# A change to a kernel

A Trainium2 kernel in raw Bass for eight cores. Each change is traced through the code before it is run; then its result is given, and at the end why.

## The inputs

From the reference program:

~~~python
D_MODEL = 1024
BATCH = 8
SEQ = 2048
DEPTH = 2
SSM_WIDTH = D_MODEL // 2
SSM_GROUP = 16
SSM_GROUPS = SSM_WIDTH // SSM_GROUP
SSM_STATE = 64
DT_MIN = 1e-3
DT_MAX = 1e-1
CONV_WIDTH = D_MODEL // 2
CONV_KERNEL = 31
POOL_WIDTH = D_MODEL // 2
POOL_WINDOWS = (2, 4, 8, 16)
POOL_GROUP = POOL_WIDTH // len(POOL_WINDOWS)
N_BRANCHES = 3
IN_WIDTH = SSM_WIDTH + 2 * CONV_WIDTH + POOL_WIDTH + N_BRANCHES * D_MODEL
FFN_HIDDEN = ((8 * D_MODEL + 3 * 256 - 1) // (3 * 256)) * 256
EPS = 1e-6
kernel_name = 'hybrid_s5_conformer_pool_gated_block'
def setup_inputs(seed: int = 0) -> dict:
    key = jax.random.key(seed)
    ks = iter(jax.random.split(key, 40))
    f32 = jnp.float32
    def nrm(shape, scale):
        return jax.random.normal(next(ks), shape, f32) * scale
    L, D, G, N, P = DEPTH, D_MODEL, SSM_GROUPS, SSM_STATE, SSM_GROUP
    n_idx = jnp.arange(N, dtype=f32)
    inputs = {
        'x': nrm((BATCH, SEQ, D), 1.0),
        'norm1': 1.0 + nrm((L, D), 0.02),
        'w_in': nrm((L, D, IN_WIDTH), D ** -0.5),
        'b_gate': nrm((L, N_BRANCHES * D), 0.01),
        'ssm_a_re': -0.5 + nrm((L, G, N), 0.01),
        'ssm_a_im': math.pi * n_idx + nrm((L, G, N), 0.01),
        'ssm_log_dt': jax.random.uniform(next(ks), (L, G), f32,
                                         math.log(DT_MIN), math.log(DT_MAX)),
        'ssm_b_re': nrm((L, G, N, P), (2.0 * P) ** -0.5),
        'ssm_b_im': nrm((L, G, N, P), (2.0 * P) ** -0.5),
        'ssm_c_re': nrm((L, G, P, N), (2.0 * N) ** -0.5 * 4.0),
        'ssm_c_im': nrm((L, G, P, N), (2.0 * N) ** -0.5 * 4.0),
        'ssm_d': nrm((L, G, P), 1.0),
        'ssm_w_glu': nrm((L, SSM_WIDTH, SSM_WIDTH), SSM_WIDTH ** -0.5),
        'ssm_b_glu': nrm((L, SSM_WIDTH), 0.01),
        'ssm_w_proj': nrm((L, SSM_WIDTH, D), SSM_WIDTH ** -0.5),
        'conv_w_dw': nrm((L, CONV_KERNEL, 1, CONV_WIDTH), CONV_KERNEL ** -0.5),
        'conv_b_dw': nrm((L, CONV_WIDTH), 0.01),
        'conv_ln_g': 1.0 + nrm((L, CONV_WIDTH), 0.02),
        'conv_ln_b': nrm((L, CONV_WIDTH), 0.01),
        'conv_w_proj': nrm((L, CONV_WIDTH, D), CONV_WIDTH ** -0.5),
        'pool_w_group': nrm((L, len(POOL_WINDOWS), POOL_GROUP, POOL_GROUP), POOL_GROUP ** -0.5),
        'pool_scale': 1.0 + nrm((L, POOL_WIDTH), 0.02),
        'pool_w_proj': nrm((L, POOL_WIDTH, D), POOL_WIDTH ** -0.5),
        'w_out': nrm((L, D, D), D ** -0.5),
        'norm2': 1.0 + nrm((L, D), 0.02),
        'ffn_w_gate': nrm((L, D, FFN_HIDDEN), D ** -0.5),
        'ffn_w_up': nrm((L, D, FFN_HIDDEN), D ** -0.5),
        'ffn_w_down': nrm((L, FFN_HIDDEN, D), FFN_HIDDEN ** -0.5),
        'final_norm': 1.0 + nrm((D,), 0.02),
    }
    return inputs
~~~

## The kernel

This version passes the check below. Parts that the changes do not touch are left out, as marked.

~~~python
import numpy as np
import concourse.bass as bass
import concourse.mybir as mybir
from concourse.bass_utils import run_bass_kernel_spmd
F32 = mybir.dt.float32
BF16 = mybir.dt.bfloat16
AF = mybir.ActivationFunctionType
ALU = mybir.AluOpType
MAGIC = 12582912.0
TWO_PI = 6.283185307179586
NL = 2
ORD = (3, 0, 1, 2)
NB = 4
# ... lines 14 to 29 left out
for _m in range(4):
    for _a in range(POOL_A[_m]):
        for _b in range(NB):
            _v = pool_tile(_m, _b, _a)
            if _v is not None and _v not in POOL_TILES:
                POOL_TILES.append(_v)
NPT = len(POOL_TILES)
# ... lines 37 to 47 stand in the diff
    for f0, nf in FCHUNKS:
        order += [("f", f) for f in range(f0, f0 + nf)]
# ... lines 50 to 55 left out
class Stream:
    def __init__(self, name):
        self.name, self.items = name, []
    def put(self, fn, after, tok=None):
        tok = tok or Tok(self)
        waits = []
        for t in after:
            if t is not None:
                t.used = True
                waits.append(t)
        self.items.append((fn, waits, tok))
# ... lines 67 to 70 left out
def build_program():
    nc = bass.Bass("TRN2", target_bir_lowering=False)
    def din(name, shape):
        return nc.dram_tensor(name, list(shape), F32, kind="ExternalInput").ap()
# ... lines 75 to 85 left out
    s_k = nc.dram_tensor("k_mid", [128, 16, 2, 128], BF16, kind="Internal").ap()
    s_tab = nc.dram_tensor("tab_mid", [NL, 4, 128, 2, 4, 256], F32, kind="Internal").ap()
# ... lines 88 to 93 left out
    o_x = o_h + 32768
    o_ra = o_x + 65536
    o_rd = o_ra + 16384
    o_rb = o_rd + 16512
# ... lines 98 to 100 left out
    def at(name, shape, dt, off):
        return nc.alloc_sbuf_tensor_at(name, [128] + list(shape), dt, offset=off)
    COLS = at("cols_s", [NCOL], F32, o_const)
# ... lines 104 to 107 left out
    IDX = at("idx", [257], F32, o_const + 2752)
    EPSC = at("epsc", [2], F32, o_const + 3808)
# ... lines 110 to 118 left out
    UD = at("ud", [16, 2, 256], BF16, o_ra)
    G = at("g", [4, NB, 512], BF16, o_ra)
    UC = at("uc", [16, 2, 258], BF16, o_rd)
# ... lines 122 to 128 stand in the diff
          at("mg2", [8, 512], BF16, o_rc), at("mg3", [8, 512], BF16, o_rc + 8192)]
    HPREV = at("hprev", [16, 2, 256], BF16, o_x)
    TAB = [at("tab%d" % i, [2, 4, 256], F32, o_x + 16384 + 8192 * i) for i in range(2)]
    YB = at("yb", [4, 2048], BF16, o_x + 16384)
    KM = at("km", [16, 2, 128], BF16, o_x + 32768)
    WPR = at("wpr", [4, 1024], BF16, o_x + 32768)
    TG = [at("tg%d" % i, [512], F32, o_x + 40960 + 2048 * i) for i in range(3)]
# ... lines 136 to 138 left out
    CSQ = [at("csq%d" % i, [4, 512], BF16, o_x + 51200 + 4096 * i) for i in range(2)]
    LA = at("la", [2, 512], F32, o_x + 59392)
    PT = at("pt", [NPT, 32], BF16, o_x + 63488)
# ... lines 142 to 149 stand in the diff
    RS = {"rb": [at("rs_rb%d" % i, [512], F32, o_rb + 8192 + 2048 * i) for i in range(2)],
          "s": [at("rs_s%d" % i, [512], F32, o) for i, o in enumerate((o_rc + 16384, o_x + 14336))]}
# ... lines 152 to 156 left out
    BBAR = at("bbar", [2, 16, 16], F32, o_re + 4352)
# ... lines 158 to 170 stand in the diff
    streams = (pe, act, dve, pool, sp)
    dsems = []
    def dsem(name):
        d = DSem(nc.alloc_semaphore("d_" + name))
        dsems.append(d)
        return d
    def tt(out, a, b, op, after, eng=None):
        return (eng or dve).put(lambda e: e.tensor_tensor(out=out, in0=a, in1=b, op=op), after)
    def ts(out, a, s1, op0, after, s2=None, op1=None, eng=None):
        if op1 is None:
            return (eng or dve).put(lambda e: e.tensor_scalar(out=out, in0=a, scalar1=s1, scalar2=None, op0=op0), after)
        return (eng or dve).put(lambda e: e.tensor_scalar(out=out, in0=a, scalar1=s1, scalar2=s2, op0=op0, op1=op1), after)
    def stt(out, a, s, b, op0, op1, after):
        return dve.put(lambda e: e.scalar_tensor_tensor(out=out, in0=a, scalar=s, in1=b, op0=op0, op1=op1), after)
    def cp(out, a, after, eng=None):
        return (eng or dve).put(lambda e: e.tensor_copy(out=out, in_=a), after)
    def actv(out, a, func, after, bias=None, scale=None):
        kw = {}
        if bias is not None:
            kw["bias"] = bias
        if scale is not None:
            kw["scale"] = scale
        return act.put(lambda e: e.activation(out=out, in_=a, func=func, **kw), after)
    def mset(eng, out, val, after=()):
        return eng.put(lambda e: e.memset(out, val), after)
    def mm(out, pairs, after, tp=None, start=True, stop=True):
# ... lines 197 to 203 left out
    def dma(eng, out, in_, d, after):
        d.n += 1
        tok = Tok(None, d, 16 * d.n)
        eng.put(lambda e: e.dma_start(out=out, in_=in_), list(after) + [d.tok], tok)
        d.tok = tok
        return tok
    def dmas(eng, pairs, d, after):
        d.n += len(pairs)
        tok, part = Tok(None, d, 16 * d.n), Tok(None, d)
        for k, (o, i) in enumerate(pairs):
            eng.put(lambda e, o=o, i=i: e.dma_start(out=o, in_=i), list(after) + [d.tok] if k == 0 else [],
                   tok if k == len(pairs) - 1 else part)
# ... lines 216 to 226 stand in the diff
    slot_tok = [None] * len(loads)
    nx = {"load": 0, "use": 0}
    def pump(upto=NL * NW, behind=()):
        while nx["load"] < min(len(loads), upto):
# ... lines 231 to 233 left out
            l, i, _ = loads[n]
            after = [slot_rel[n - NSLOT]] if n >= NSLOT else list(behind)
            slot_tok[n] = dma(pool, SLOT[n % NSLOT][:, :], d_w[l, i], slot_sem[n % NSLOT], after)
            nx["load"] += 1
    def slot(l, kind, i):
        n = nx["use"]
        nx["use"] += 1
        assert loads[n][0] == l and loads[n][2] == (kind, i), (loads[n], l, kind, i)
        return n, SLOT[n % NSLOT], slot_tok[n]
# ... lines 243 to 246 left out
    t_cols = dma(sp, COLS[:, :], d_cols[:, :], d_const, [])
# ... lines 248 to 250 left out
    t_ident = dma(pool, IDENT[:, :], d_ident[:, :], d_ident_sem, [])
    t_c = [mset(dve, ONESB[:, :], 1.0 / 1024.0), mset(dve, ONESH[:, :], 1.0 / 512.0),
           mset(dve, ONESF[:, :], 1.0 / 512.0), mset(dve, EPSC[:, 0:1], 1e-6), mset(dve, EPSC[:, 1:2], TWO_PI / 4.0)]
    t_onesb, t_onesh, t_onesf, t_eps, t_hpi = t_c
# ... lines 255 to 260 left out
    t_idx = t
# ... lines 262 to 267 left out
    def rot(name, n):
        return [dsem("%s%d" % (name, i)) for i in range(n)]
    h_tok = [None] * NB
    sq_free = {k: [None] * KT for k in SQ}
    rs_free = {k: [None] * 2 for k in RS}
    def norm_sq(b, kt, where, after=()):
        return actv(SQ[where][:, kt], X[:, b, kt], AF.Square, [x_tok[b][kt], sq_free[where][kt], *after])
    def norm_stat(b, where, sqs, after=()):
# ... lines 276 to 281 left out
        return actv(rs, rs, AF.Exp, [t1], scale=-0.5)
    def norm_apply(b, where, gbase, t_rs, dst, after=()):
        toks = []
        for kt in range(KT):
            toks.append(stt(dst(kt), X[:, b, kt], col(gbase + kt), RS[where][b % 2][:, :], ALU.mult, ALU.mult,
                            [t_rs, t_cols, x_tok[b][kt], *after]))
# ... lines 288 to 294 stand in the diff
        return tt(x, x, tmp, ALU.subtract, [t])
    def gens(l, begin):
# ... lines 297 to 301 left out
        S = lambda i: ST[:, i]
        dt_, dre, fr, r8, fr8, fre, fim, u0, u1, u2, u3 = (S(i) for i in range(11))
        zero = [mset(pool, BPS[l][0][:, :], 0.0, begin)] * 2 if l else [mset(pool, BPS[l][i][:, :], 0.0) for i in range(2)]
        PH = PHS[l]
        t_dt = actv(dt_, ldt, AF.Exp, [t_cols] + begin)
# ... lines 307 to 333 stand in the diff
        t_den = dve.put(lambda e: e.reciprocal(out=u0, in_=u0), [t1])
        t_nr = ts(u1, PK[:, 0, :, 1], -1.0, ALU.add, [t_pr, t1])
        ni = PK[:, 1, :, 1]
        yield
        ta = tt(u2, u1, are, ALU.mult, [t_nr])
        tb = tt(u3, ni, aim, ALU.mult, [t_pi])
        ta = tt(u2, u2, u3, ALU.add, [ta, tb])
        t_fre = tt(fre, u2, u0, ALU.mult, [ta, t_den])
        ta = tt(u2, ni, are, ALU.mult, [t_fre])
        tb = tt(u3, u1, aim, ALU.mult, [])
        ta = tt(u2, u2, u3, ALU.subtract, [ta, tb])
# ... lines 345 to 359 left out
        for g in range(2):
            for ri in range(2):
                t_f.append(actv(FBT[:, :, ri, 16 * g:16 * g + 16], BBAR[:, ri], AF.Identity, [t_br, t_bi, t_cols] + begin,
                                scale=col(C_M64 + g)))
        yield
        A, B, C = (x for x in GT3)
# ... lines 366 to 372 stand in the diff
            q = slice(4 * pt, 4 * pt + 4)
            pr = PK[:, 0, q].unsqueeze(3).to_broadcast([128, 4, 9, 16])
            pi = PK[:, 1, q].unsqueeze(3).to_broadcast([128, 4, 9, 16])
            cr = CRAW[:, 0, q].unsqueeze(2).to_broadcast([128, 4, 9, 16])
            ci = CRAW[:, 1, q].unsqueeze(2).to_broadcast([128, 4, 9, 16])
            wc[pt] = []
            for ri, (D, x, y, op) in enumerate(((A, cr, ci, ALU.add), (C, ci, cr, ALU.subtract))):
                i = 2 * ri
                ta = tt(D[:, :], pr, x, ALU.mult, [t_pr, t_cc, free[i]])
                tb = tt(B[:, :], pi, y, ALU.mult, [t_pi, t_cc, free[1]])
                td = tt(D[:, :], D[:, :], B[:, :], op, [ta, tb])
                free[1] = td
                for g in range(2):
                    wc[pt].append(actv(WC[:, q, ri, :, 16 * g:16 * g + 16], D[:, :], AF.Identity, [td, t_cols] + wc_after(),
                                       scale=col(C_M64 + g)))
                free[i] = wc[pt][-1]
# ... lines 389 to 395 stand in the diff
                i = bank()
# ... lines 397 to 410 left out
                t_ev += [t1, t2]
# ... lines 412 to 418 stand in the diff
        def powers(pt):
# ... lines 420 to 434 left out
        def in_mats(pt):
# ... lines 436 to 451 left out
            if l:
                w1_free[0] = dma(sp, s_w1[:, 4 * pt:4 * pt + 4], W1ST[:, :], d_w1, t_ev)
# ... lines 454 to 495 stand in the diff
                yield from powers(pt + 1)
            yield from in_mats(pt)
# ... lines 498 to 524 stand in the diff
                return False
        return True
    def drain(g):
        for _ in g:
            pass
    def layer(l):
# ... lines 531 to 534 left out
        S = {}
# ... lines 536 to 542 left out
        def spread(b, k, dst, toks):
# ... lines 544 to 546 left out
            if dst is UD:
                pairs = [(UD[to].rearrange("p (m g) a c -> p m g (a c)", g=4)[:, :, gg], rows(gg)) for gg in range(4)]
            elif dst is UC:
                pairs = [(UC[to, :, a, 2:258].rearrange("p (m g) c -> p m g c", g=4)[:, :, gg], rows(gg)[:, :, 256 * a:256 * a + 256])
                         for gg in range(4) for a in range(2)]
# ... lines 552 to 558 stand in the diff
            k = b
            after = S["x0_free" if b < 2 else "x2_free"]
            ws = S["ws_u"]
            te = []
            for m in range(4):
                n, w, tw = ws[m // 2]
                i, t = proj8(w, m % 2, b, [tw])
                te.append(actv(STG[k][:, m], ps[:, i], AF.Identity, [t] + after + S["stg_free"][k]))
                bank_free[i] = te[-1]
                if b == NB - 1 and m % 2:
                    give_back(n, t)
                if m < 3:
                    yield
# ... lines 572 to 578 stand in the diff
            for m in range(4):
                n, w, tw = ws[m // 2]
                i, t = proj8(w, m % 2, b, [tw])
                te.append(actv(STG[k][:, m], ps[:, i], AF.Identity, [t] + after + S["stg_free"][k]))
                bank_free[i] = te[-1]
                if b == NB - 1 and m % 2:
                    give_back(n, t)
                if m < 3:
                    yield
            S["uc"].append(spread(b, k, UC, te + S["rd_free"]))
            yield
        def c_blk(b):
            k = 2 + b % 2
            ws = S["ws_c"]
            tv = []
            for m in range(4):
                n, w, tw = ws[m]
                ia, ta = proj8(w, 0, b, [tw])
# ... lines 597 to 603 stand in the diff
                bank_free[ia] = tv[-1]
                S["tg_free"][r] = tv[-1]
# ... lines 606 to 611 left out
        def taps(T_, pads, g, a):
# ... lines 613 to 622 stand in the diff
            for m in range(4):
# ... lines 624 to 663 left out
        def scan(pt):
            tb = TAB[pt % 2]
# ... lines 666 to 671 stand in the diff
            t2 = tt(T[1], si, sim, ALU.mult, [])
# ... lines 673 to 691 left out
            gre, gim = T[1], T[3]
            ta = tt(T[0], co, gre, ALU.mult, tg[0])
# ... lines 694 to 700 stand in the diff
            tb_ = tt(T[2], si, gre, ALU.mult, [th])
            yield
            th2 = tt(HPREV[:, 4 * pt:4 * pt + 4, 1], T[0], T[2], ALU.add, [ta, tb_])
# ... lines 704 to 716 stand in the diff
            qs = [4 * pt + c for c in range(4)]
# ... lines 718 to 736 left out
        def glu(b):
            n, w, tw = S["glu"]
            ib, tm = [], None
            for m in range(4):
                i = bank()
                tm = mm(ps[:, i], [(w[:, kt * 512 + m * 128:kt * 512 + m * 128 + 128],
                                    G[:, kt, b]) for kt in range(4)],
                        [tw, bank_free[i]] + S["g"][b])
                ib.append((i, tm))
            if b == NB - 1:
                give_back(n, tm)
            S["s5"][b] = []
            for m, (i, t) in enumerate(ib):
                te = actv(ps[:, i], ps[:, i], AF.Tanh, [t, t_hb], bias=HB[:, l, 24 + m:25 + m], scale=0.5)
                g = G[:, m, b]
                tv = stt(g, ps[:, i], 1.0, g, ALU.add, ALU.mult, [te, tm])
                bank_free[i] = tv
                S["s5"][b].append(tv)
        def conv(b):
            tc = []
            for m in range(4):
                i = bank()
                after = [bank_free[i]] + S["hc"] + S["pads"]
                for a in range(9):
                    for gg in range(4):
# ... lines 762 to 766 left out
                        t = mm(halves(ps[32 * gg:32 * gg + 32, i]),
                               [(w[:, (n % 64) * 32:(n % 64) * 32 + 32], taps(HC, 4, 4 * gg + m, a))], after,
                               tp=(0, 32 * gg), start=a == 0, stop=a == 8)
# ... lines 770 to 787 stand in the diff
            t_sq = mm(ps[:, j], [(ONESH[:, :], CSQ[b % 2][:, r]) for r in range(4)], [S["sq"][b], bank_free[j], t_onesh])
            S["csq_free"][b % 2] = t_sq
            mu, rs = LT[b % 2][:, 0], LT[b % 2][:, 1]
            te = actv(mu, ps[:, i], AF.Identity, [t_mu, S["tmp_free"]] + S["tg_free"] + S["lt_free"][b % 2])
            bank_free[i] = te
            tv = tt(rs, mu, mu, ALU.mult, [te])
            tv = tt(rs, ps[:, j], rs, ALU.subtract, [tv, t_sq])
            bank_free[j] = tv
            S["var"][b] = (te, tv)
        def ln_rs(b):
            rs = LT[b % 2][:, 1]
            te = actv(rs, rs, AF.Ln, [S["var"][b][1], t_eps], bias=EPSC[:, 0:1], scale=1.0)
            S["rs"][b] = te
# ... lines 801 to 807 stand in the diff
            S["ln"][b] = t2
# ... lines 809 to 818 stand in the diff
            tm, S["wpr"] = None, []
            for g in range(4):
                for h in range(2):
                    i = bank()
                    o = (g % 2) * 1024 + h * 512
                    tm = mm(ps[:, i], [(WGS[:, g], ws[g // 2][1][:, o:o + 512])], [ws[0][2], ws[1][2], bank_free[i], tg[g]])
                    te = actv(WPR[:, g, h * 512:(h + 1) * 512], ps[:, i], AF.Identity, [tm, S["st2"]])
                    bank_free[i] = te
                    S["wpr"].append(te)
            for n, _, _ in ws:
                give_back(n, tm)
            S["fold"] = tm
# ... lines 831 to 840 left out
        def merge(j, b, ws, early=False):
# ... lines 842 to 847 left out
            for k in range(3):
# ... lines 849 to 866 left out
                last = t
            t1 = tt(acc[:, 1], acc[:, 1], acc[:, 2], ALU.add, prods[1:])
            t2 = stt(MG[b][:, j], acc[:, 0], 0.5, acc[:, 1], ALU.mult, ALU.add,
                     [t1, prods[0]] + S["mg_free"] + (S["acce_free"] if b > 1 else []))
# ... lines 871 to 882 stand in the diff
        def x_places():
            S["x0_free"], S["x1_free"], S["x2_free"], S["x3_free"] = xf
# ... lines 885 to 893 stand in the diff
                for i, _ in enumerate(scan(pt)):
# ... lines 895 to 903 stand in the diff
            def finish(b):
                t = norm_stat(b, "s", sqs[b], xf[0] if b == 1 else [])
# ... lines 906 to 964 stand in the diff
            S["pads"] = [mset(pool, UC[:, :, :, 0:2], 0.0, S["rd_free"]),
                         mset(pool, HC[:, :, :, 0:4], 0.0, S["re_free"])]
            S["w1"] = [[dma(sp, W1[:, 4 * pt:4 * pt + 4], s_w1[:, 4 * pt:4 * pt + 4], d_w1l[pt], lay["rb_free"] + out["w1"])]
# ... lines 968 to 1038 stand in the diff
        ln_silu(2)
        ln_silu(3)
        S["acc_free"] = [S["yb"][2][-1], S["yb"][3][-1]]
        dead = [S["fold"], S["tmp_free"], *S["po"], *S["lt_free"][0], *S["lt_free"][1], *S["csq_free"], S["la_free"]]
        def x_load(b, after):
            t = dma(sp, X[:, b], x_in[:, b], x_sem[b][0], after + (lay["spill"][b] if l else []))
            x_tok[b] = [t] * KT
        x_load(3, dead)
        for j in range(8):
            for b in range(2 if j == 0 else 0, NB):
                last = merge(j, b, ws)
            give_back(ws[0][0], last)
            give_back(ws[1][0], last)
# ... lines 1052 to 1058 stand in the diff
        sqs = [[] for _ in range(NB)]
        def w_out(b):
            todo = []
            for dp in range(8):
# ... lines 1063 to 1073 left out
                    sqs[b] += [norm_sq(b, d, "rb", S["rb_done"]) for d in todo]
                    todo = []
# ... lines 1076 to 1082 stand in the diff
            w_out(b)
# ... lines 1084 to 1099 left out
        gen = None
# ... lines 1101 to 1139 left out
        if gen is not None:
            drain(gen)
# ... lines 1142 to 1149 left out
        def next_norm(b):
            if l + 1 < NL:
                h_tok[b] = norm_apply(b, "rb", (l + 1) * LC, norm_stat(b, "rb", sqs[b]), lambda kt: H[:, b, kt])
                ts_ = dma(sp, s_x[:, b], X[:, b], spill_sem[b], x_tok[b])
                lay["spill"][b] = [ts_]
                lay["x_free"][b] = [ts_, h_tok[b][-1]]
            else:
                t = norm_apply(b, "rb", NL * LC, norm_stat(b, "rb", sqs[b]), lambda kt: X[:, b, kt])
                final.append(dma(sp, d_out[:, b], X[:, b], out_sem[b], t))
# ... lines 1159 to 1177 left out
    tab_sems = rot("tabl", 2)
    d_wgr, d_w1l, d_kl = dsem("wgr"), rot("w1l", 4), dsem("kl")
    d_pt_sem = dsem("pt")
    d_stg = rot("stg", 6)
    spill_sem = rot("spill", 4)
    out_sem = rot("out", 4)
    lay = {"up_free": [], "spill": [None] * NB, "ra_free": [], "rd_free": [], "re_free": [], "rb_free": []}
    gen0 = gens(0, [])
    step(gen0)
    for b in range(NB):
        for k in range(4):
            t = dma(sp, X[:, b, 2 * k:2 * k + 2], d_x[:, b, 2 * k:2 * k + 2], x_sem[b][k], [])
# ... lines 1190 to 1198 left out
    for s in streams:
        n = 0
        for _, _, tok in s.items:
            if tok.dsem is None and tok.used:
# ... lines 1203 to 1205 left out
    def replay(s, e):
        seen = {}
        def wait(t):
            if t.dsem is None and t.stream is s and s is pe:
                return
            sem = t.dsem.sem if t.dsem is not None else esem[t.stream.name]
            key = id(t.dsem) if t.dsem is not None else t.stream.name
# ... lines 1213 to 1215 left out
        for fn, waits, tok in s.items:
            for t in sorted(waits, key=lambda t: -t.val):
                wait(t)
            ins = fn(e)
            if tok.dsem is not None:
# ... lines 1221 to 1342 left out
~~~

## The check

Each version is built for the chip and then run in the instruction-level simulator with its race detector on. The run must end, and the outputs must be finite and agree with the reference within bounds. A version can fail by a data race, a semaphore race, a deadlock, NaN or inf, wrong values, a read of memory that it has not written, or a refusal by the build. The simulator fills memory that was never written with NaN and refuses most reads of bytes that still belong to an earlier tile.

## Change 1, to the kernel above

~~~diff
--- before.py
+++ after.py
@@ -37,11 +37,7 @@
 def slot_order(l):
     u, p = [("u", c) for c in range(2)], [("p", c) for c in range(2)]
     c, cd = [("c", m) for m in range(4)], [("cd", i) for i in range(9)]
-    if l == 0:
-        order = u + p + c
-    else:
-        order = u + [c[0], p[0], c[1], c[2], p[1], c[3]]
-    order += cd[:5] + [("glu", 0)] + cd[5:] + [("wpc", 0), ("wpc", 1)]
+    order = u + p + c + cd[:7] + [("glu", 0)] + cd[7:] + [("wpc", 0), ("wpc", 1)]
     for j in range(8):
         order += [("mA", j), ("mB", j)]
     order += [("wo", i) for i in range(4)]
@@ -122,7 +118,7 @@
     PO = at("po", [4, NB, 512], BF16, o_rd)
     ACTB = at("actb", [NB, 8, 512], BF16, o_ra)
     W1 = at("w1", [16, 2, 2, 128], BF16, o_rb)
-    CV = at("cv", [2, 4, 512], F32, o_rb)
+    CV = [at("cv%d" % i, [4, 512], F32, o) for i, o in enumerate((o_rb, o_rb + 8192, o_x, o_x + 8192))]
     WC = at("wc", [16, 2, 9, 32], BF16, o_rc)
     HC = at("hc", [16, 2, 260], BF16, o_re)
     MG = [at("mg0", [8, 512], BF16, o_re), at("mg1", [8, 512], BF16, o_re + 8192),
@@ -142,8 +138,8 @@
     WGS = at("wgs", [4, 128], BF16, o_x + 63488)
     EDGE = at("edge", [4, 4, 2, 2], F32, o_x + 63488 + 1792)
     assert NPT * 64 <= 1792
-    ACC = [at("acc%d" % i, [3, 512], F32, o_rb + 8192 * i) for i in range(2)]
-    GT = [at("gt%d" % i, [512], F32, o_x + 2048 * i) for i in range(8)]
+    ACC = [at("acc%d" % i, [3, 512], F32, o_x + 8192 * i) for i in range(2)]
+    GT = [at("gt%d" % i, [512], F32, o_rb + 2048 * i) for i in range(8)]
     ACCE = [at("acce%d" % i, [3, 512], F32, o_rc + 8192 * i) for i in range(2)]
     STG = [at("stg%d" % i, [4, 512], BF16, o_x + o) for i, o in enumerate((0, 4096, 32768, 36864, 8192, 12288))]
     SQ = {k: at("sq_" + k, [8, 512], BF16, o) for k, o in (("rb", o_rb), ("s", o_rc))}
@@ -158,13 +154,14 @@
     CRAW = at("craw", [2, 16, 16], F32, o_re + 6400)
     GT3 = [at("gt3_%d" % i, [4, 9, 16], F32, o_re + 8448 + 2304 * i) for i in range(3)]
     G9A = at("g9a", [16, 9], F32, o_re + 15360)
-    PHS = [[at("ph%d" % i, [2, 2, 256], F32, o_x + 8192 + 4096 * i) for i in range(2)],
+    PHS = [[at("ph%d" % i, [2, 2, 256], F32, o) for i, o in
+            enumerate(o_rd + 4096 * k for k in range(4))],
            [at("ph1_%d" % i, [2, 2, 256], F32, o_re + o) for i, o in enumerate((2304, 6400, 10496))]]
     FBT = at("fbt", [16, 2, 32], BF16, o_re + 2304)
     BPS = [[at("bp%d" % i, [2, 4, 8, 32], BF16, o_rc + 8192 + 4096 * i) for i in range(2)],
            [at("bp2", [2, 4, 8, 32], BF16, o_rb)] * 2]
     W1ST = at("w1st", [4, 2, 2, 128], BF16, o_rb + 4096)
-    KSTS = [[at("kst%d" % i, [4, 2, 128], BF16, o_x + 40960 + 2048 * i) for i in range(4)],
+    KSTS = [[at("kst%d" % i, [4, 2, 128], BF16, o_x + 40960 + 2048 * i) for i in range(2)] * 2,
             [at("kst", [4, 2, 128], BF16, o_rb + 8192)] * 4]
     ps = nc.alloc_psum_tensor("ps", [128, 8, 512], F32)
     pe, act, dve, pool, sp = (Stream(n) for n in ("pe", "act", "dve", "pool", "sp"))
@@ -216,11 +213,17 @@
         d.tok = tok
         return tok
     bank_free = [None] * 8
-    turn = {"gen": 0, "from": list(range(8))}
+    turn = {"gen": 0, "from": list(range(8)), "at": [0] * 8}
     def bank():
-        i = turn["from"][turn["gen"] % len(turn["from"])]
+        i = min(turn["from"], key=lambda i: turn["at"][i])
         turn["gen"] += 1
+        turn["at"][i] = turn["gen"]
         return i
+    def quad():
+        k = min((k for k in (0, 4) if k in turn["from"]), key=lambda k: max(turn["at"][k:k + 4]))
+        turn["gen"] += 1
+        turn["at"][k:k + 4] = [turn["gen"]] * 4
+        return [k, k + 1, k + 2, k + 3]
     loads = [(l, i, what) for l in range(NL) for i, what in enumerate(slot_order(l))]
     slot_sem = [dsem("slot%d" % i) for i in range(NSLOT)]
     slot_rel = [None] * len(loads)
@@ -288,7 +291,7 @@
         rs_free[where][b % 2] = toks[-1]
         return toks
     d_gen = rot("gen", 4)
-    d_scr = rot("scr", 6)
+    d_scr = rot("scr", 8)
     gen_out = [dict() for _ in range(NL)]
     def wrap(x, tmp, after):
         t = ts(tmp, x, MAGIC, ALU.add, after, -MAGIC, ALU.add)
@@ -307,27 +310,69 @@
         yield
         t_dre = tt(dre, dt_, are, ALU.mult, [t_dt])
         t_fr = stt(fr, aim, 1.0 / TWO_PI, dt_, ALU.mult, ALU.mult, [t_dt])
-        t_fr = wrap(fr, u0, [t_fr])
-        yield
         k9 = IDX[:, 0:9].unsqueeze(1).to_broadcast([128, 16, 9])
         t_mg = tt(G9C[:, :], dre.unsqueeze(2).to_broadcast([128, 16, 9]), k9, ALU.mult, [t_dre, t_idx] + begin)
         t_mg = actv(G9C[:, :], G9C[:, :], AF.Exp, [t_mg])
+        t_fr = wrap(fr, u0, [t_fr])
+        t = ts(fr8, fr, 8.0, ALU.mult, [t_fr])
+        t_fr8 = wrap(fr8, u0, [t])
+        yield
+        t_ld = out["tab"] = []
+        ph_free = out["ph_free"] = {n: [] for n in range(8)}
+        made = {}
+        def ph(hq):
+            return hq % 3 if l else hq
+        def place(hq):
+            if l == 0 and hq > 3:
+                sl = slice(2 * (hq % 2), 2 * (hq % 2) + 2)
+                return TAB[hq // 2 % 2][:, 1, sl], TAB[hq // 2 % 2][:, 0, sl]
+            return PH[ph(hq)][:, 0], PH[ph(hq)][:, 1]
+        def rot_a(hq):
+            n = ph(hq)
+            for i in range(2):
+                made[hq] = actv(place(hq)[0][:, i], IDX[:, 1:257], AF.Identity, [t_fr8, t_idx] + ph_free[n],
+                                scale=fr8[:, 2 * hq + i:2 * hq + i + 1])
+        def rot(first, last):
+            rot_a(first)
+            yield
+            for hq in range(first, last):
+                n = ph(hq)
+                x, y = place(hq)
+                t = ts(y, x, MAGIC, ALU.add, [made[hq]] + ph_free[n], -MAGIC, ALU.add)
+                t = tt(x, x, y, ALU.subtract, [t])
+                if hq + 1 < last:
+                    rot_a(hq + 1)
+                yield
+                ta = actv(y, x, AF.Abs, [t])
+                tb = actv(x, x, AF.Sin, [t, ta], scale=TWO_PI)
+                ta = actv(y, y, AF.Sin, [ta, t_hpi], bias=EPSC[:, 1:2], scale=-TWO_PI)
+                if l == 0:
+                    t_ld.append([ta, tb])
+                    yield
+                    continue
+                o = s_tab[l, hq // 2][:, :, 2 * (hq % 2):2 * (hq % 2) + 2]
+                ph_free[n] = [dma(sp, o[:, 1], x, d_scr[2 * (hq % 4)], [tb]), dma(sp, o[:, 0], y, d_scr[2 * (hq % 4) + 1], [ta])]
+                t_ld.append(ph_free[n])
+                yield
+        ra = out["ra"] = iter(()) if l else rot(0, 4)
+        next(ra, None)
         t = tt(G9A[:, :], fr.unsqueeze(2).to_broadcast([128, 16, 9]), k9, ALU.mult, [t_fr, t_idx])
-        yield
         t = wrap(G9A[:, :], G9B[:, :], [t])
         yield
+        next(ra, None)
         t_s = actv(PK[:, 1], G9A[:, :], AF.Sin, [t], scale=TWO_PI)
         t = ts(G9A[:, :], G9A[:, :], 0.25, ALU.add, [t_s])
         t = wrap(G9A[:, :], G9B[:, :], [t])
         yield
+        next(ra, None)
         t_co = actv(PK[:, 0], G9A[:, :], AF.Sin, [t], scale=TWO_PI)
+        next(ra, None)
         t_pi = tt(PK[:, 1], PK[:, 1], G9C[:, :], ALU.mult, [t_s, t_mg])
         t_pr = tt(PK[:, 0], PK[:, 0], G9C[:, :], ALU.mult, [t_co, t_mg])
         t_r8 = cp(r8, G9C[:, :, 8], [t_mg])
-        t = ts(fr8, fr, 8.0, ALU.mult, [t_fr])
-        t_fr8 = wrap(fr8, u0, [t])
         out["r8"] = t_r8
         yield
+        next(ra, None)
         t1 = tt(u0, are, are, ALU.mult, [t_fr8])
         t2 = tt(u1, aim, aim, ALU.mult, [])
         t1 = tt(u0, u0, u1, ALU.add, [t1, t2])
@@ -366,7 +411,7 @@
         free = [t_bi, t_bi, t_bi]
         d_w1, d_k = d_gen[2], d_gen[3]
         w1_free, k_free, wc = [None, None], [None, None], [None] * 4
-        out["w1"], out["k"] = [], []
+        out["w1"], out["k"], k_two = [], [], []
         def wc_after():
             return begin if l else [bp_free[0], bp_free[1], sq_free["s"][0], rs_free["s"][0]]
         def out_mats(pt):
@@ -389,7 +434,7 @@
                 yield
         def inside(pt):
             dst = KSTS[l][pt][:, :]
-            kb = lay["x_free"][2] if l == 0 else begin
+            kb = lay["x_free"][2] + (k_two[pt - 2] if pt > 1 else []) if l == 0 else begin
             t_ev = []
             for q4 in range(4):
                 q = 4 * pt + q4
@@ -412,7 +457,8 @@
                 if q4 % 2:
                     yield
             out["kpe"] = t
-            out["k"] = [dma(sp, s_k[:, 4 * pt:4 * pt + 4], dst, d_k, t_ev)]
+            out["k"] = [dma(act if l == 0 else sp, s_k[:, 4 * pt:4 * pt + 4], dst, d_k, t_ev)]
+            k_two.append(out["k"])
             if l:
                 k_free[0] = k_free[1] = out["k"][0]
         bp_free, t_bp = [None, None], [None] * 4
@@ -454,42 +500,7 @@
                 out["w1"] = [w1_free[0]]
             else:
                 out["w1"] = out["w1"] + t_ev
-        t_ld = []
-        ph_free = {}
-        made = {}
-        def rot_a(hq):
-            n = hq % len(PH)
-            for i in range(2):
-                made[hq] = actv(PH[n][:, 0, i], IDX[:, 1:257], AF.Identity, [t_fr8, t_idx] + ph_free[n],
-                                scale=fr8[:, 2 * hq + i:2 * hq + i + 1])
-        def rot(first, last):
-            rot_a(first)
-            yield
-            for hq in range(first, last):
-                n = hq % len(PH)
-                x, y = PH[n][:, 0], PH[n][:, 1]
-                t = ts(y, x, MAGIC, ALU.add, [made[hq]] + ph_free[n], -MAGIC, ALU.add)
-                t = tt(x, x, y, ALU.subtract, [t])
-                if hq + 1 < last:
-                    rot_a(hq + 1)
-                yield
-                ta = actv(y, x, AF.Abs, [t])
-                sl = slice(2 * (hq % 2), 2 * (hq % 2) + 2)
-                if l == 0 and hq < 4:
-                    dst = TAB[hq // 2]
-                    tb = actv(dst[:, 1, sl], x, AF.Sin, [t] + lay["x_free"][1], scale=TWO_PI)
-                    ta = actv(dst[:, 0, sl], y, AF.Sin, [ta, t_hpi], bias=EPSC[:, 1:2], scale=-TWO_PI)
-                    ph_free[n] = [ta, tb]
-                    t_ld.append([ta, tb])
-                else:
-                    tb = actv(x, x, AF.Sin, [t, ta], scale=TWO_PI)
-                    ta = actv(y, y, AF.Sin, [ta, t_hpi], bias=EPSC[:, 1:2], scale=-TWO_PI)
-                    o = s_tab[l, hq // 2][:, :, sl]
-                    lastp = dma(sp, o[:, 1], x, d_scr[2 * n], [tb])
-                    lastc = dma(sp, o[:, 0], y, d_scr[2 * n + 1], [ta])
-                    ph_free[n] = [lastp, lastc]
-                    t_ld.append([lastp, lastc])
-                yield
+        out["rot"] = rot
         yield from powers(0)
         for pt in range(4):
             if l == 0 and pt < 3:
@@ -498,27 +509,20 @@
             if l and pt < 3:
                 yield from powers(pt + 1)
                 yield
-        if l == 0:
-            ph_free = {0: lay["x_free"][0], 1: lay["x_free"][0] + [rs_free["s"][1]]}
-            out["tab"] = t_ld
-            yield from rot(0, 4)
         yield from out_mats(0)
         yield from out_mats(1)
+        yield from out_mats(2)
+        yield from out_mats(3)
         yield from inside(0)
-        yield from out_mats(2)
         yield from inside(1)
-        yield from out_mats(3)
         yield from inside(2)
         yield from inside(3)
         out["wc"] = [wc[3][-1]]
         out["re"] = [free[0], free[1], free[2], out["kpe"], wc[3][-1]]
-        if l == 0:
-            yield from rot(4, 8)
-        else:
-            ph_free = {n: out["re"] for n in range(3)}
-            out["tab"] = t_ld
+        if l:
+            ph_free.update({n: out["re"] for n in range(3)})
             yield from rot(0, 8)
-        out["end"] = t_ld[5] + t_ld[6] + t_ld[7] + out["w1"] + out["k"]
+        out["end"] = (t_ld[5] + t_ld[6] + t_ld[7] if l else []) + out["w1"] + out["k"]
     def step(g, n=1):
         for _ in range(n):
             if next(g, "end") == "end":
@@ -552,7 +556,7 @@
             else:
                 pairs = [(HC[to, 4 * gg:4 * gg + 4, :, 4:260].rearrange("p m a c -> p (m a) c"),
                           rows(gg).rearrange("p m (a c) -> p (m a) c", a=2)) for gg in range(4)]
-            t = dmas(act if dst is UD else sp, pairs, d_stg[k], toks)
+            t = dmas(act if dst is UD and l else sp, pairs, d_stg[k], toks)
             S["stg_free"][k] = [t]
             return t
         def u_blk(b):
@@ -572,7 +576,7 @@
             S["ud"].append(spread(b, k, UD, te + S["ra_free"]))
             yield
         def p_blk(b):
-            k = 4 + b % 2 if l else b
+            k = 4 + b % 2
             after = S["x2_free" if k in (2, 3) else "x0_free"]
             ws = S["ws_p"]
             te = []
@@ -597,7 +601,7 @@
                 ib, tb = proj8(w, 1, b, [])
                 r = S["tg_i"] % 3
                 S["tg_i"] += 1
-                te = actv(TG[r][:, :], ps[:, ib], AF.Tanh, [tb, S["tg_free"][r]] + S["x2_free"] + S["kst_free"], scale=0.5)
+                te = actv(TG[r][:, :], ps[:, ib], AF.Tanh, [tb, S["tg_free"][r]] + S["x2_free"], scale=0.5)
                 bank_free[ib] = te
                 tv.append(stt(STG[k][:, m], TG[r][:, :], 1.0, ps[:, ia], ALU.add, ALU.mult,
                               [te, ta] + S["x2_free"] + S["stg_free"][k]))
@@ -613,10 +617,6 @@
             w = 256 + pads
             o = [g * 2 * w + ((h - a) % 2) * w + pads + (h - a) // 2 for h in range(2)]
             return bass.AP(T_, o[0], [[32 * w, 128], [o[1] - o[0], 2], [1, 256]])
-        def quad():
-            S["quad"] += 1
-            k = 4 * (S["quad"] % 2) if 0 in turn["from"] else 4
-            return [k, k + 1, k + 2, k + 3]
         def pool_edge():
             i = bank()
             after = [bank_free[i], t_ident] + S["uc"] + S["pads"]
@@ -666,6 +666,14 @@
             co, si = tb[:, 0], tb[:, 1]
             T = [TMP[:, i] for i in range(4)]
             sre, sim = ps[:, 0:4, 0:256], ps[:, 0:4, 256:512]
+            drain(S["rots"])
+            want_tabs()
+            rots = iter(())
+            if l == 0 and pt in (1, 2):
+                for i in range(2):
+                    out["ph_free"][2 * pt + 2 + i] = [S["tab_free"][1 - pt % 2]]
+                rots = out["rot"](2 * pt + 2, 2 * pt + 4)
+            S["rots"] = rots
             first = [S["st1"], S["tmp_free"]] + S["tab"][pt] + S["x23_free"]
             t1 = tt(T[0], co, sre, ALU.mult, first)
             yield
@@ -694,7 +702,7 @@
             yield
             tb_ = tt(T[2], si, gim, ALU.mult, tg[1])
             yield
-            th = tt(HPREV[:, 4 * pt:4 * pt + 4, 0], T[0], T[2], ALU.subtract, [ta, tb_] + S["x0_free"] + S["hp_free"]())
+            th = tt(HPREV[:, 4 * pt:4 * pt + 4, 0], T[0], T[2], ALU.subtract, [ta, tb_] + S["x0_free"] + S["hp_free"](pt))
             yield
             ta = tt(T[0], co, gim, ALU.mult, [th])
             yield
@@ -704,13 +712,24 @@
             S["tmp_free"] = th2
             S["hprev"] += [th, th2]
             S["tab_free"][pt % 2] = th2
-            if pt < 2:
-                load_tab(pt + 2)
+            S["scanned"] = pt + 1
             yield
         d_tabl = S["d_tabl"] = tab_sems
         def load_tab(pt):
+            if l == 0 and pt > 1:
+                S["tab"][pt] = out["tab"][2 * pt] + out["tab"][2 * pt + 1]
+                return
+            if l == 0:
+                pairs = [(TAB[pt][:, k, 2 * i:2 * i + 2], PHS[0][2 * pt + i][:, 1 - k]) for i in range(2) for k in range(2)]
+                S["tab"][pt] = [dmas(sp, pairs, d_tabl[pt], out["tab"][2 * pt] + out["tab"][2 * pt + 1] + S["x1_free"])]
+                S["rd_free"] = S["rd_free"] + S["tab"][pt]
+                return
             S["tab"][pt] = [dma(sp, TAB[pt % 2][:, :], s_tab[l, pt], d_tabl[pt % 2],
                                 [S["tab_free"][pt % 2]] + out["tab"][2 * pt] + out["tab"][2 * pt + 1] + S["x1_free"])]
+        def want_tabs():
+            for pt in range(4):
+                if S["tab"][pt] is None and len(out["tab"]) >= 2 * pt + 2 and pt < S["scanned"] + 2:
+                    load_tab(pt)
         def st2(pt):
             bs = quad()
             after = [bank_free[i] for i in bs] + S["hprev"][2 * pt:2 * pt + 2] + S["km"] + S["ud"] + out["wc"]
@@ -770,18 +789,18 @@
                         after = []
                         if n % 64 == 63:
                             give_back(S["cd"][n // 64][0], t)
-                te = actv(CV[:, b % 2, m], ps[:, i], AF.Identity, [t, t_cols] + S["cv_free"][b % 2],
+                te = actv(CV[b][:, m], ps[:, i], AF.Identity, [t, t_cols],
                           bias=col(c_cb + m), scale=0.5)
                 bank_free[i] = te
                 tc.append(te)
             S["conv"] = t
             S["cvt"][b] = tc
         def ln_sum(b):
-            tc, cv = S["cvt"][b], CV[:, b % 2]
+            tc, cv = S["cvt"][b], CV[b]
             ta = tt(LA[:, 0:2], cv[:, 0:2], cv[:, 2:4], ALU.add, tc + [S["la_free"], S["tmp_free"]])
             S["la_free"] = tt(LT[b % 2][:, 1], LA[:, 0], LA[:, 1], ALU.add, [ta, S["tmp_free"]] + S["tg_free"] + S["lt_free"][b % 2])
             S["la"][b] = S["la_free"]
-            S["sq"][b] = tt(CSQ[b % 2][:, :], cv, cv, ALU.mult, tc + [S["csq_free"][b % 2], S["tmp_free"]])
+            S["sq"][b] = tt(CSQ[b % 2][:, :], cv[:, :], cv[:, :], ALU.mult, tc + [S["csq_free"][b % 2], S["tmp_free"]])
         def ln_stat(b):
             i, j = bank(), bank()
             t_mu = mm(ps[:, i], [(ONESF[:, :], LT[b % 2][:, 1])], [S["la"][b], bank_free[i], t_onesf])
@@ -801,7 +820,7 @@
         def ln_apply(b):
             mu, rs = LT[b % 2][:, 0], LT[b % 2][:, 1]
             te = actv(rs, rs, AF.Exp, [S["rs"][b]], scale=-0.5)
-            cv = CV[:, b % 2]
+            cv = CV[b][:, :]
             t1 = tt(cv, cv, mu.unsqueeze(1).to_broadcast([128, 4, 512]), ALU.subtract, [S["var"][b][0], S["sq"][b]] + S["cvt"][b])
             t2 = tt(cv, cv, rs.unsqueeze(1).to_broadcast([128, 4, 512]), ALU.mult, [t1, te])
             S["lt_free"][b % 2] = [t2]
@@ -809,10 +828,9 @@
         def ln_silu(b):
             S["yb"][b] = []
             for r in range(4):
-                te = actv(YB[:, r, b * 512:(b + 1) * 512], CV[:, b % 2, r], AF.Silu, [S["ln"][b], t_cols] + S["tab_end"],
+                te = actv(YB[:, r, b * 512:(b + 1) * 512], CV[b][:, r], AF.Silu, [S["ln"][b], t_cols] + S["tab_end"],
                           bias=col(c_lnb + r), scale=col(c_lng + r))
                 S["yb"][b].append(te)
-            S["cv_free"][b % 2] = S["yb"][b]
         def fold(ws):
             t_g = dma(sp, WGRF[:, :], d_wgrp[l], d_wgr, S["tg_free"])
             tg = [actv(WGS[:, g], WGRF[:, g], AF.Copy, [t_g, t_cols, S["pool_pe"]], scale=col(c_psc + g)) for g in range(4)]
@@ -871,12 +889,12 @@
             free_[i0] = t2
             S["mg"][b].append(t2)
             return last
-        S.update(tg_i=0, tg_free=[None] * 3, hc=[], uc=[], po=[], tab=[None] * 4, tab_free=[None] * 2, tmp_free=None,
-                 hprev=[], g=[[] for _ in range(4)], s5=[None] * 4, gt_i=0, gt_free=[None] * 8, cv_free=[[], []], ud=[], cd={}, quad=0,
+        S.update(tg_i=0, tg_free=[None] * 3, hc=[], uc=[], po=[], tab=[None] * 4, scanned=0, tab_free=[None] * 2, tmp_free=None,
+                 hprev=[], g=[[] for _ in range(4)], s5=[None] * 4, gt_i=0, gt_free=[None] * 8, ud=[], cd={},
                  csq_free=[None, None], la_free=None, la=[None] * 4, sq=[None] * 4, cvt=[None] * 4, lt_free=[[], []], yb=[None] * 4, acc_i=0,
                  acc_free=[None] * 2, mg=[[] for _ in range(4)], var=[None] * 4, rs=[None] * 4, ln=[None] * 4)
         S["stg_free"] = {k: [] for k in range(6)}
-        S["kst_free"], S["hp_free"] = [], lambda: []
+        S["hp_free"], S["rots"] = None, iter(())
         S["ra_free"], S["rd_free"], S["re_free"] = lay["ra_free"], lay["rd_free"], lay["re_free"]
         xf = lay["x_free"]
         S["up_free"] = lay["up_free"]
@@ -885,9 +903,9 @@
             if None not in xf:
                 S["x23_free"] = xf[2] + xf[3]
                 S["pt"] = dma(pool, PT[:, :], d_pt[:, :], d_pt_sem, S["x3_free"])
-        def begin_ssm():
-            load_tab(0)
-            load_tab(1)
+        def all_of(blk):
+            for b in range(NB):
+                yield from blk(b)
         def ssm():
             st1(0)
             for pt in range(4):
@@ -895,9 +913,10 @@
                     yield
                     if i == 12 and pt < 3:
                         st1(pt + 1)
+                    if i > 4 and i % 2 == 0:
+                        step(S["rots"])
         if l == 0:
             g0 = lay["gen0"]
-            S["pads"] = [mset(pool, UC[:, :, :, 0:2], 0.0)]
             sqs = {}
             def squares(b):
                 sqs[b] = [norm_sq(b, kt, "s") for kt in range(KT)]
@@ -906,59 +925,69 @@
                 h_tok[b] = norm_apply(b, "s", 0, t, lambda kt: H[:, b, kt])
                 xf[b] = [h_tok[b][-1]]
                 x_places()
-            step(g0, 10)
+            step(g0, 6)
+            ra = out["ra"]
+            step(ra, 1)
             squares(0)
+            step(ra, 2)
             finish(0)
+            squares(1)
+            step(g0, 1)
+            finish(1)
+            drain(ra)
+            step(g0, 3)
+            S["ws_u"] = [slot(l, "u", c) for c in range(2)]
+            load_tab(0)
+            load_tab(1)
+            drain(u_blk(0))
             step(g0, 2)
-            squares(1)
-            S["ws_u"] = [slot(l, "u", c) for c in range(2)]
-            ub = u_blk(0)
+            squares(2)
+            ub = u_blk(1)
+            step(ub, 1)
+            finish(2)
+            drain(ub)
+            squares(3)
+            step(g0, 4)
+            ub = u_blk(2)
+            step(ub, 1)
+            finish(3)
+            drain(ub)
+            step(g0, 4)
+            ub = u_blk(3)
             step(ub, 2)
-            finish(1)
             step(g0, 2)
             drain(ub)
-            squares(2)
-            ub = u_blk(1)
-            step(ub, 2)
-            finish(2)
-            step(g0, 1)
-            drain(ub)
-            step(g0, 3)
-            squares(3)
-            ub = u_blk(2)
-            step(ub, 2)
-            finish(3)
-            drain(ub)
-            step(g0, 3)
-            for _ in u_blk(3):
+            step(g0, 2)
+            S["pads"] = [mset(pool, UC[:, :, :, 0:2], 0.0, S["rd_free"])]
+            S["ws_p"] = [slot(l, "p", c) for c in range(2)]
+            S["ws_c"] = [slot(l, "c", m) for m in range(4)]
+            sc = ssm()
+            S["w1"] = [out["w1"]] * 4
+            S["hp_free"] = lambda pt: S["stg_free"][(0, 1, 4, 5)[pt]]
+            for k, _ in enumerate(all_of(p_blk)):
+                step(g0, 1)
+                if k == 7:
+                    turn["from"] = [4, 5, 6, 7]
+                if k >= 7:
+                    step(sc, 2)
+            while "re" not in out:
+                step(g0)
+                step(sc, 2)
+            S["re_free"], S["x2_free"] = out["re"], S["x2_free"] + out["k"]
+            S["pads"].append(mset(pool, HC[:, :, :, 0:4], 0.0, S["re_free"]))
+            for k, _ in enumerate(all_of(c_blk)):
                 step(g0, 2)
-            S["ws_p"] = [slot(l, "p", c) for c in range(2)]
-            for b in range(NB):
-                for _ in p_blk(b):
-                    step(g0, 2)
-            turn["from"] = [4, 5, 6, 7]
-            S["tab"][0], S["tab"][1] = out["tab"][0] + out["tab"][1], out["tab"][2] + out["tab"][3]
-            S["w1"] = [out["w1"]] * 4
-            sc = ssm()
-            S["ws_c"] = [slot(l, "c", m) for m in range(4)]
-            S["hp_free"] = lambda: S["stg_free"][0] + S["stg_free"][1] + out["end"]
-            S["kst_free"], S["re_free"] = out["k"], out["re"]
-            S["pads"].append(mset(pool, HC[:, :, :, 0:4], 0.0, S["re_free"]))
-            for b in range(NB):
-                for i, _ in enumerate(c_blk(b)):
-                    step(g0, 3)
-                    step(sc, 4)
-                    if i == 1 and b:
-                        pool_sums(b - 1)
-                if b == 0:
-                    drain(g0)
+                want_tabs()
+                step(sc, 4)
+                if k == 5:
                     pool_edge()
-            pool_sums(3)
+            drain(g0)
         else:
             turn["from"] = [4, 5, 6, 7]
             S["x0_free"], S["x1_free"] = xf[0], xf[1]
             S["ws_u"] = [slot(l, "u", c) for c in range(2)]
-            begin_ssm()
+            load_tab(0)
+            load_tab(1)
             drain(u_blk(0))
             lay["last_norm"]()
             x_places()
@@ -968,71 +997,61 @@
                        for pt in range(4)]
             for b in range(1, NB):
                 drain(u_blk(b))
-            S["hp_free"] = lambda: [t for k in (0, 1, 4, 5) for t in S["stg_free"][k]]
+            S["hp_free"] = lambda pt: S["stg_free"][(0, 1, 4, 5)[pt]]
             sc = ssm()
-            wc_ = [slot(l, "c", 0), None, None, None]
-            wp_ = [slot(l, "p", 0), None]
-            wc_[1], wc_[2] = slot(l, "c", 1), slot(l, "c", 2)
-            wp_[1], wc_[3] = slot(l, "p", 1), slot(l, "c", 3)
-            S["ws_c"], S["ws_p"] = wc_, wp_
-            cs = (None for b in range(NB) for _ in c_blk(b))
-            pb = (None for b in range(NB) for _ in p_blk(b))
-            for _ in range(8):
-                step(cs)
+            S["ws_p"] = [slot(l, "p", c) for c in range(2)]
+            S["ws_c"] = [slot(l, "c", m) for m in range(4)]
+            for k, _ in enumerate(all_of(p_blk)):
+                if k > 3:
+                    step(sc, 2)
+                    want_tabs()
+            for _ in all_of(c_blk):
                 step(sc, 3)
-                for _ in range(2):
-                    step(pb)
-                    step(sc, 1)
-            for _ in cs:
-                step(sc, 3)
-            drain(pb)
+                want_tabs()
             pool_edge()
         drain(sc)
         turn["from"] = list(range(8))
         S["km"] = [dma(sp, KM[:, :], s_k, d_kl, S["x2_free"] + out["k"] + S["stg_free"][2] + S["stg_free"][3])]
         S["tab_end"] = [S["tab_free"][0], S["tab_free"][1]]
+        for m in range(4):
+            pool_sums(m)
         conv(0)
         ln_sum(0)
-        if l:
-            pool_sums(0)
-            pool_sums(1)
         conv(1)
         ln_sum(1)
-        if l:
-            pool_sums(2)
-            pool_sums(3)
         st2(0)
         ln_stat(0)
         st2(1)
-        st2(2)
         ln_stat(1)
-        st2(3)
         ln_rs(0)
         ln_rs(1)
         ln_apply(0)
         ln_apply(1)
+        st2(2)
+        st2(3)
+        conv(2)
         S["glu"] = slot(l, "glu", 0)
         glu(0)
+        ln_sum(2)
         glu(1)
+        conv(3)
+        glu(2)
+        ln_sum(3)
+        glu(3)
+        fold([slot(l, "wpc", h) for h in range(2)])
+        ln_stat(2)
+        ln_stat(3)
         ln_silu(0)
         ln_silu(1)
-        conv(2)
-        glu(2)
-        ln_sum(2)
-        glu(3)
-        conv(3)
-        ln_stat(2)
-        ln_sum(3)
-        fold([slot(l, "wpc", h) for h in range(2)])
         lay["up_free"] = S["po"]
         S["late"] = [S["st2"]]
         S["mg_free"] = [S["conv"], S["st2"]]
         S["acce_free"] = [None, None]
+        S["gt_free"] = [S["yb"][i // 4][-1] for i in range(8)]
         ws = (slot(l, "mA", 0), slot(l, "mB", 0))
-        ln_stat(3)
+        merge(0, 0, ws, True)
         ln_rs(2)
         ln_rs(3)
-        merge(0, 0, ws, True)
         ln_apply(2)
         ln_apply(3)
         merge(0, 1, ws, True)
@@ -1052,7 +1071,7 @@
             if j < 7:
                 ws = (slot(l, "mA", j + 1), slot(l, "mB", j + 1))
         t_last = last
-        x_load(0, [t_last] + S["gt_free"])
+        x_load(0, [t_last] + S["acc_free"])
         x_load(1, [t_last])
         x_load(2, [t_last])
         ws = [slot(l, "wo", i) for i in range(4)]
@@ -1076,7 +1095,7 @@
                 if b == ORD[-1] and dp % 2:
                     give_back(n, t)
             S["mg_last"] = t
-        S["rb_done"] = S["acc_free"]
+        S["rb_done"] = S["gt_free"]
         def norm2(b):
             h_tok[b] = norm_apply(b, "rb", c_g2, norm_stat(b, "rb", sqs[b]), lambda kt: H[:, b, kt], [t_last])
         for b in ORD:
~~~

### Trace

1. Hunks in order.
- `slot_order`: one order for both layers, with `cd[:7]` before `glu`.
- `CV`: four 8192-byte tiles at o_rb, o_rb+8192, o_x and o_x+8192.
- `ACC` moves to o_x, `GT` to o_rb.
- `PHS[0]`: four 4096-byte tiles in o_rd. `KSTS[0]`: two tiles used twice.
- `bank`/`quad`: oldest bank first. `d_scr`: eight semaphores.
- `gens`: `rot` moves up, and for layer 0 is split into 0-4 early and 4-8 inside `scan`, straight into `TAB`.
- `inside`: `k_two` wait and the act queue. `out_mats` runs 0 to 3 together.
- `spread`: UD goes on sp in layer 0. `p_blk` uses STG 4/5. `kst_free` is removed.
- `scan`, `load_tab`, `want_tabs`, `hp_free(pt)`: table loading changes.
- `conv`/`ln_*`: `cv_free` is gone.
- The layer-0 and layer-1 schedules and the tail order change, as do `x_load(0)` and `rb_done`.

2. Does the slot order match use? The order is u,u,p,p,c×4. Both layers call `slot` for u, then p, then c×4. Nine cd slots of 64 blocks give 576 = 4×144, so `conv(b)` appears to use blocks 144b to 144b+143 (the index line is left out). conv(0) ends in slot 2, conv(1) in slot 4 (287//64), conv(2) in slot 6 (431//64), conv(3) in slot 8. `slot(l, "glu", 0)` follows conv(2), so seven cd slots precede it. This matches; the old `cd[:5]` fits the same formula with glu after conv(1). Six slots (p,p,c×4) are held at once after u is given back. The old layer 1 held the same six, so a None in `slot_tok` is not introduced.

3. PHS[0] in o_rd: 4×4096 = 16384, within 16512. Who else uses these bytes? UC does. `load_tab` for layer 0, pt 0 and 1, appends its DMA token to `S["rd_free"]`. The UC pad memset and `spread(..., te + S["rd_free"])` are issued later and wait for it. The pairs map `TAB[pt][:, k]` from `PHS[0][..][:, 1-k]`. x (sin) is at 0 and y (cos) at 1, while TAB wants cos at 0. That is correct, with shapes [128,2,256] on both sides. The destination lies in X block 1, and `S["x1_free"]` was set by `finish(1)`, which precedes the call. `dmas` counts four transfers, so its token is 64, and a later layer-1 `dma` waits on `d.tok`. The semaphore has no ambiguous fill.

4. Is `out["tab"]` ready then? `rot(0,4)` has 9 yields. gens takes five by its `next(ra, None)` calls, the schedule takes 1+2, and `drain(ra)` finishes it before `load_tab(0)`. Entries 0 to 3 exist. `rot_a` reads `fr8`, which is wrapped before `ra` is made, and u0 is reused only after `[t_fr8]`.

5. `rot(4,8)` into TAB. At scan(1), `ph_free[4]` and `ph_free[5]` become `[tab_free[0]]`, the end of scan(0). `place(4)` is TAB[0] rows 0:2 and `place(5)` rows 2:4. scan(1) reads TAB[1]. At scan(2), ph_free 6 and 7 are `tab_free[1]`, the end of scan(1), and the writes go to TAB[1] while TAB[0] is read. `drain(S["rots"])` and then `want_tabs()` at the start of scan(2) make entries 4 and 5 exist; `pt < scanned+2` is 2 < 4. scan(3) works the same way with entries 6 and 7. `first` carries those tokens. In place, `Abs` precedes the Sin over x by `[t, ta]`. The fr8 reads are on act ahead of layer 1's `t_dt`, and layer 1's fr8 write depends on that. The tables hold.

6. Layer 1 tables: `ph(hq)` is hq%3 over three tiles, with DMA semaphores 2*(hq%4) up to 7, inside the eight of `d_scr`. Tile reuse waits for both DMAs. `load_tab(2)` waits for `tab_free[0]`.

7. KST: tile 0 is reused by pt 2, and `k_two[pt-2]` is waited. Each DMA on `d_k` also waits on the previous `d.tok`, so the last token covers all. TG overlaps both tiles (40960 to 45056), and `S["x2_free"] + out["k"]` is set before `all_of(c_blk)`, after the `while "re" not in out` loop. The removed `kst_free` is replaced.

8. HPREV against STG: scan pt writes 4096 bytes at 4096·pt, which are STG 0, 1, 4 and 5 in that order, exactly `(0, 1, 4, 5)[pt]`. Is the token new enough? scan(0) starts at k=7, after the u blocks. scan(2) comes tens of steps later, after p_blk(2) and p_blk(3). In layer 1, 24 steps during p do not reach scan(2) by the printed yield density. `RS["s"][1]` (o_x+14336) lies under STG[5]. Its last reader is norm_apply(3), and p_blk(1)'s act write waits on a matmul issued after u_blk(3), which needed H block 3. The Trainium skill's page on TensorE says matmuls complete in program order, so that closes.

9. `S["w1"] = [out["w1"]] * 4` captures a list that `in_mats` rebinds. Is the last `in_mats` issued by then? The steps are 1+6+1+3+2+4+4+2+2 = 25. Seven printed yields precede `powers(0)`, leaving 18 for four `powers` and four `in_mats`, whose yields are left out, along with any in lines 345 to 359. The old schedule had far more slack. Likewise `out_mats` must not be issued before `finish(3)`, at 17 steps, since WC covers `SQ["s"]`. The old code reached `finish(3)` after 19 steps with one more early yield, so the new position is no later in gens. The w1 capture stays open on unseen lines.

10. Four CV tiles without frees. CV[0] and CV[1] cover W1, read by st1 on pe before conv, and `te` waits on conv's matmul. CV[2] and CV[3] cover HPREV, whose readers st2(0..3) are all issued before conv(2), again pe order. Each tile is filled by `conv` once per layer. GT[0..3] lie on CV[0] and GT[4..7] on CV[1]; `gt_free[i] = yb[i//4][-1]` is set after `ln_silu(0)` and `ln_silu(1)` and before the first merge. ACC0 and ACC1 lie on CV[2] and CV[3]; `acc_free` takes yb[2] and yb[3]. The early merges use ACCE, guarded by `late`.

11. Tail: `x_load(0)` now waits for `acc_free`, the tiles in X block 0. `rb_done = gt_free` guards SQ "rb" and, through the sums, RS "rb" on GT4 and GT5. LT: ln_sum(2) follows ln_apply(0), so `lt_free[0]` is set. LA goes through `la_free`, and CSQ[0] is free after ln_stat(0). fold waits for st2 for WPR and for pool_pe for WGS; wpc slots are taken after glu(3) gave glu back.

12. Banks: `bank` picks the least recent, so glu's four are distinct. `quad` offers k=4 only when `from` is [4..7], and every user waits on `bank_free`. pool_sums in order 0..3 writes PO[m] at 4096m, which reaches only UC[m] and the 32-byte tail of UC[m-1], already read.

13. Queues: act and sp issue in emission order, and every wait names an already emitted token, so no cycle forms. The k DMA on act is legal (HWDGE).

14. Weighing: no printed line shows a missing order. The riskiest new access is the rot(4,8) write into TAB, closed by `out["ph_free"][2 * pt + 2 + i] = [S["tab_free"][1 - pt % 2]]`. What remains is the early capture of `out["w1"]`, which would be a race if `in_mats(3)` came late and no other wait covered its writes. The forecast is a pass.

Verdict before the run: it passes the check (chance of passing: 77 in 100).

### Result

The version passed the check.

## Why change 1 passed

A near version failed with a data race:

~~~text
RaceCondition: Single-core race (core 0)
WRITE(kst0_145) without proper synchronization with prior op WRITE(tmp_90) which is DVE instruction #155, but this WRITE is only synchronized with DVE instructions through #152.
Prior Instruction I-3566 : DVE TensorTensor out=[dt.float32@tmp_90_set+3072:[[4096, 128], [1, 1024]]] in=[dt.float32@tab0_79_set+1024:[[2048, 128], [1, 1024]], dt.float32@ps_set:[[4096, 128], [512, 4], [1, 256]]] op=AluOpType.mult  update:S[s_dve]++1
[cut]
~~~

From that version to this one (the hunks that bear on the fault; one other is left out):

~~~diff
--- before.py
+++ after.py
@@ -162,5 +162,5 @@
            [at("bp2", [2, 4, 8, 32], BF16, o_rb)] * 2]
     W1ST = at("w1st", [4, 2, 2, 128], BF16, o_rb + 4096)
-    KSTS = [[at("kst%d" % i, [4, 2, 128], BF16, o_x + 59392 + 2048 * i) for i in range(2)] * 2,
+    KSTS = [[at("kst%d" % i, [4, 2, 128], BF16, o_x + 40960 + 2048 * i) for i in range(2)] * 2,
             [at("kst", [4, 2, 128], BF16, o_rb + 8192)] * 4]
     ps = nc.alloc_psum_tensor("ps", [128, 8, 512], F32)
@@ -435,5 +435,5 @@
         def inside(pt):
             dst = KSTS[l][pt][:, :]
-            kb = lay["x_free"][3] + (k_two[pt - 2] if pt > 1 else []) if l == 0 else begin
+            kb = lay["x_free"][2] + (k_two[pt - 2] if pt > 1 else []) if l == 0 else begin
             t_ev = []
             for q4 in range(4):
@@ -974,5 +974,5 @@
                 step(g0)
                 step(sc, 2)
-            S["re_free"] = out["re"]
+            S["re_free"], S["x2_free"] = out["re"], S["x2_free"] + out["k"]
             S["pads"].append(mset(pool, HC[:, :, :, 0:4], 0.0, S["re_free"]))
             for k, _ in enumerate(all_of(c_blk)):
@@ -1010,44 +1010,38 @@
                 want_tabs()
             pool_edge()
-            pool_sums(0)
-            pool_sums(1)
         drain(sc)
         turn["from"] = list(range(8))
         S["km"] = [dma(sp, KM[:, :], s_k, d_kl, S["x2_free"] + out["k"] + S["stg_free"][2] + S["stg_free"][3])]
-        S["la_free"] = out["k"][0]
         S["tab_end"] = [S["tab_free"][0], S["tab_free"][1]]
-        if l == 0:
-            pool_sums(0)
-            pool_sums(1)
+        for m in range(4):
+            pool_sums(m)
         conv(0)
         ln_sum(0)
         conv(1)
         ln_sum(1)
-        pool_sums(2)
-        pool_sums(3)
         st2(0)
         ln_stat(0)
         st2(1)
         ln_stat(1)
-        st2(2)
-        st2(3)
-        conv(2)
-        conv(3)
         ln_rs(0)
         ln_rs(1)
         ln_apply(0)
         ln_apply(1)
-        ln_sum(2)
-        ln_sum(3)
+        st2(2)
+        st2(3)
+        conv(2)
         S["glu"] = slot(l, "glu", 0)
         glu(0)
+        ln_sum(2)
         glu(1)
+        conv(3)
+        glu(2)
+        ln_sum(3)
+        glu(3)
+        fold([slot(l, "wpc", h) for h in range(2)])
+        ln_stat(2)
+        ln_stat(3)
         ln_silu(0)
         ln_silu(1)
-        glu(2)
-        glu(3)
-        ln_stat(2)
-        ln_stat(3)
-        fold([slot(l, "wpc", h) for h in range(2)])
         lay["up_free"] = S["po"]
         S["late"] = [S["st2"]]
~~~

The likeliest break is where layer 0's K staging tiles sit, because `inside` now runs while `scan` is already using its temporaries.

The near version put them at `o_x + 59392 + 2048 * i`, 59392 to 63488. Its message pairs WRITE(kst0_145) with the earlier WRITE(tmp_90) at +3072: 12288 bytes into TMP, the plane T[3]. The `TMP` line is left out. The message's 4096-element row makes TMP 16384 bytes, so a start at 47104, where TG ends and which puts TMP's end at PT, lays T[3] exactly on those tiles (inferred). There `kb` waited only for `lay["x_free"][3]` and `k_two`, never for `scan`, so the write was ordered only through DVE #152, not #155.

This version uses `o_x + 40960 + 2048 * i`, 40960 to 45056, below TMP and inside X block 2. `kb` names `lay["x_free"][2]`, and `k_two[pt - 2]` guards reuse of each tile. The next tenant is TG. Its tanh waits on `S["x2_free"]`, to which `S["x2_free"] + out["k"]` is added before `all_of(c_blk)`. `LA`, at 59392, no longer overlaps, so `S["la_free"] = out["k"][0]` can go.

The deciding rule, that overlapping writes to SBUF need a wait or an explicit drain between them, here even with both on DVE, comes from the message.

On a chip. No chip run of this version is shown, and a pass in the simulator leaves that open.

The trace in hindsight. Step 7 decided it: it closes tile reuse and the TG overlap. It never compared the tiles with TMP, the neighbour that raced in the near version, and the weighing named TAB as the riskiest access instead.

Step 12 is false in "the 32-byte tail of UC[m-1]". UC takes 4×1032 = 4128 bytes per m and PO 4096, so the overlap is 32m bytes: 32, 64, 96. The closure survives if `pool_sums(m-1)` has read that group; its lines are left out.

The pass settles, for the simulator, step 9's doubt about capturing `out["w1"]`. Steps 2, 8, 9 and 12 leaned on left-out lines (the conv index, yields in `scan`, `powers` and `in_mats`, `pool_sums`).

To carry over. When a staging buffer moves and its producer is interleaved with another generator, list every tile over its new bytes and check both the wait before its first write and the wait that hands the bytes to the next tenant.
